# Semaphores for the constant loads (decode mask and head-diagonal mask) in the `finish` phase

A Trainium2 kernel in raw Bass, reviewed for correctness before it was run.

## The reference

~~~python
import jax, jax.numpy as jnp
from jax import lax
import numpy as np
D_MODEL = 1024
BATCH = 1
SEQ = 2048
DEPTH = 1
DEC_BATCH = 8
DEC_SEQ = 8
PAST_LEN = 2048
PAGE_SIZE = 128
HEAD_DIM = 64
HEADS_PER_GROUP = D_MODEL // 128
ATTN_GROUPS = ((128, 1), (512, 4), (2048, 16))
N_GROUPS = 3
ATTN_HEADS = N_GROUPS * HEADS_PER_GROUP
ATTN_QKV_WIDTH = ATTN_HEADS * HEAD_DIM
ATTN_WIDTH = HEADS_PER_GROUP * HEAD_DIM
ROPE_DIM = HEAD_DIM // 4
ROPE_THETA = 500000.0
BAND_BLOCK = 128
GLA_HEADS = 4
GLA_DK = D_MODEL // 16
GLA_DV = D_MODEL // 8
GLA_KEY_WIDTH = GLA_HEADS * GLA_DK
GLA_VAL_WIDTH = GLA_HEADS * GLA_DV
GLA_GATE_RANK = 16
GLA_TAU = 16.0
GLA_CHUNK = 64
NORM_EPS = 1e-6
IN_WIDTH = 3 * ATTN_QKV_WIDTH + ATTN_WIDTH + 2 * GLA_KEY_WIDTH + 2 * GLA_VAL_WIDTH + GLA_GATE_RANK + 2 * D_MODEL
kernel_name = "dilated_window_gla_hybrid_step"
def rms_norm(x, w):
    xf = x.astype(jnp.float32)
    y = xf * lax.rsqrt(jnp.mean(xf * xf, axis=-1, keepdims=True) + NORM_EPS)
    return (y * w.astype(jnp.float32)).astype(x.dtype)
def partial_rope(x, pos):
    half = ROPE_DIM // 2
    inv_freq = 1.0 / (ROPE_THETA ** (jnp.arange(half, dtype=jnp.float32) * (2.0 / ROPE_DIM)))
    ang = pos.astype(jnp.float32)[:, None] * inv_freq[None, :]
    cos = jnp.cos(ang)[:, None, :]
    sin = jnp.sin(ang)[:, None, :]
    xr = x[..., :ROPE_DIM].astype(jnp.float32)
    x1, x2 = xr[..., :half], xr[..., half:]
    rot = jnp.concatenate([x1 * cos - x2 * sin, x2 * cos + x1 * sin], axis=-1)
    return jnp.concatenate([rot.astype(x.dtype), x[..., ROPE_DIM:]], axis=-1)
def project_in(x, pos, ln_w, w_in, w_gla_a2, b_gla_a):
    B, S, _ = x.shape
    h = rms_norm(x, ln_w)
    proj = jnp.einsum('bsd,de->bse', h, w_in)
    widths = (ATTN_QKV_WIDTH, ATTN_QKV_WIDTH, ATTN_QKV_WIDTH, ATTN_WIDTH,
              GLA_KEY_WIDTH, GLA_KEY_WIDTH, GLA_VAL_WIDTH, GLA_VAL_WIDTH, GLA_GATE_RANK,
              D_MODEL, D_MODEL)
    splits = [int(c) for c in np.cumsum(widths)[:-1]]
    aq, ak, av, az, gq, gk, gv, gz, glr, mg_a, mg_b = jnp.split(proj, splits, axis=-1)
    aq = partial_rope(aq.reshape(B, S, ATTN_HEADS, HEAD_DIM), pos) * (HEAD_DIM ** -0.5)
    ak = partial_rope(ak.reshape(B, S, ATTN_HEADS, HEAD_DIM), pos)
    av = av.reshape(B, S, ATTN_HEADS, HEAD_DIM)
    gq = gq.reshape(B, S, GLA_HEADS, GLA_DK).astype(jnp.float32) * (GLA_DK ** -0.5)
    gk = gk.reshape(B, S, GLA_HEADS, GLA_DK).astype(jnp.float32)
    gv = gv.reshape(B, S, GLA_HEADS, GLA_DV).astype(jnp.float32)
    gate_pre = (jnp.einsum('bsr,rk->bsk', glr, w_gla_a2) + b_gla_a).astype(jnp.float32)
    log_a = (jax.nn.log_sigmoid(gate_pre) / GLA_TAU).reshape(B, S, GLA_HEADS, GLA_DK)
    return aq, ak, av, az, gq, gk, gv, log_a, gz, mg_a, mg_b
def dilated_window_attn_prompt(q, k, v, window, dilation):
    B, S, H, dh = q.shape
    L = S // dilation
    reach = window // dilation
    blk = BAND_BLOCK
    nblk = -(-L // blk)
    Lp = nblk * blk
    BD = B * dilation
    def to_residue_blocks(t):
        t = t.reshape(B, L, dilation, H, dh).transpose(0, 2, 1, 3, 4).reshape(BD, L, H, dh)
        t = jnp.pad(t, ((0, 0), (0, Lp - L), (0, 0), (0, 0)))
        return t.reshape(BD, nblk, blk, H, dh)
    def with_prev_block(t):
        prev = jnp.pad(t, ((0, 0), (1, 0), (0, 0), (0, 0), (0, 0)))[:, :-1]
        return jnp.concatenate([prev, t], axis=2)
    qb = to_residue_blocks(q)
    kk = with_prev_block(to_residue_blocks(k))
    vv = with_prev_block(to_residue_blocks(v))
    s = jnp.einsum('bnqhd,bnkhd->bnhqk', qb, kk).astype(jnp.float32)
    qi = jnp.arange(blk)[:, None] + blk
    ki = jnp.arange(2 * blk)[None, :]
    dist = qi - ki
    band = (dist >= 0) & (dist <= reach)
    inside = (jnp.arange(nblk)[:, None, None] > 0) | (ki[None] >= blk)
    mask = band[None] & inside
    s = jnp.where(mask[None, :, None], s, -jnp.inf)
    m = jnp.max(s, axis=-1, keepdims=True)
    p = jnp.exp(s - m)
    den = jnp.sum(p, axis=-1, keepdims=True)
    o = jnp.einsum('bnhqk,bnkhd->bnqhd', p / den, vv.astype(jnp.float32))
    lse = (m + jnp.log(den))[..., 0]
    o = o.reshape(BD, Lp, H, dh)[:, :L]
    lse = lse.transpose(0, 1, 3, 2).reshape(BD, Lp, H)[:, :L]
    o = o.reshape(B, dilation, L, H, dh).transpose(0, 2, 1, 3, 4).reshape(B, S, H, dh)
    lse = lse.reshape(B, dilation, L, H).transpose(0, 2, 1, 3).reshape(B, S, H)
    return o, lse
def dilated_window_attn_sample(q, k, v, kv_buf, window, dilation):
    DB, T, H, dh = q.shape
    W_len = kv_buf.shape[1]
    k_all = jnp.concatenate([kv_buf[:, :, 0].astype(k.dtype), k], axis=1)
    v_all = jnp.concatenate([kv_buf[:, :, 1].astype(v.dtype), v], axis=1)
    reach = window // dilation
    idx = W_len + jnp.arange(T)[:, None] - dilation * jnp.arange(reach + 1)[None, :]
    valid = idx >= 0
    idx = jnp.maximum(idx, 0)
    kg = k_all[:, idx]
    vg = v_all[:, idx]
    s = jnp.einsum('bthd,btrhd->bthr', q, kg).astype(jnp.float32)
    s = jnp.where(valid[None, :, None, :], s, -jnp.inf)
    m = jnp.max(s, axis=-1, keepdims=True)
    p = jnp.exp(s - m)
    den = jnp.sum(p, axis=-1, keepdims=True)
    o = jnp.einsum('bthr,btrhd->bthd', p / den, vg.astype(jnp.float32))
    lse = (m + jnp.log(den))[..., 0]
    return o, lse
def combine_groups(outs, lses):
    o = jnp.stack(outs, axis=0)
    w = jax.nn.softmax(jnp.stack(lses, axis=0), axis=0)
    comb = jnp.einsum('gbsh,gbshd->bshd', w, o)
    B, S = comb.shape[0], comb.shape[1]
    return comb.reshape(B, S, ATTN_WIDTH)
def gla_recurrence(q, k, v, log_a, s0, chunk):
    B, S, H, dk = q.shape
    dv = v.shape[-1]
    nc = S // chunk
    def to_chunks(t):
        return t.reshape(B, nc, chunk, H, t.shape[-1]).transpose(1, 0, 3, 2, 4)
    qc, kc, vc, gc = to_chunks(q), to_chunks(k), to_chunks(v), to_chunks(log_a)
    bc = jnp.cumsum(gc, axis=3)
    causal = jnp.tril(jnp.ones((chunk, chunk), dtype=bool))
    def step(state, inp):
        q_, k_, v_, b_ = inp
        b_last = b_[:, :, -1:, :]
        qe = q_ * jnp.exp(b_)
        ke = k_ * jnp.exp(-b_)
        att = jnp.where(causal, jnp.einsum('bhtk,bhsk->bhts', qe, ke), 0.0)
        o = jnp.einsum('bhts,bhsv->bhtv', att, v_) + jnp.einsum('bhtk,bhkv->bhtv', qe, state)
        kd = k_ * jnp.exp(b_last - b_)
        new_state = jnp.exp(b_last[:, :, 0, :, None]) * state + jnp.einsum('bhsk,bhsv->bhkv', kd, v_)
        return new_state, o
    s_fin, o = lax.scan(step, s0, (qc, kc, vc, bc))
    o = o.transpose(1, 0, 3, 2, 4).reshape(B, S, H, dv)
    return o, s_fin
def merge_out(x, o_attn, az, o_gla, gz, mg_a, mg_b, gla_norm_w, w_attn_out, w_gla_out, w_out):
    B, S, _ = x.shape
    o_gla = rms_norm(o_gla, gla_norm_w).reshape(B, S, GLA_VAL_WIDTH).astype(x.dtype)
    ya = jnp.einsum('bsc,cd->bsd', o_attn.astype(x.dtype) * jax.nn.silu(az), w_attn_out)
    yb = jnp.einsum('bsc,cd->bsd', o_gla * jax.nn.silu(gz), w_gla_out)
    mixed = jax.nn.sigmoid(mg_a) * ya + jax.nn.sigmoid(mg_b) * yb
    return x + jnp.einsum('bsd,de->bse', mixed, w_out)
def setup_inputs(seed: int = 0) -> dict:
    key = jax.random.key(seed)
    ks = jax.random.split(key, 16)
    f32 = jnp.float32
    w_lens = [min(w, PAST_LEN) for w, _ in ATTN_GROUPS]
    return {
        'x_prompt': jax.random.normal(ks[0], (BATCH, SEQ, D_MODEL), f32),
        'x_sample': jax.random.normal(ks[1], (DEC_BATCH, DEC_SEQ, D_MODEL), f32),
        'cache_kv_w128': jax.random.normal(ks[2], (DEPTH, DEC_BATCH, w_lens[0], 2, HEADS_PER_GROUP, HEAD_DIM), f32),
        'cache_kv_w512': jax.random.normal(ks[3], (DEPTH, DEC_BATCH, w_lens[1], 2, HEADS_PER_GROUP, HEAD_DIM), f32),
        'cache_kv_w2048': jax.random.normal(ks[4], (DEPTH, DEC_BATCH, w_lens[2], 2, HEADS_PER_GROUP, HEAD_DIM), f32),
        'state_gla': jax.random.normal(ks[5], (DEPTH, DEC_BATCH, GLA_HEADS, GLA_DK, GLA_DV), f32),
        'ln_w': 1.0 + 0.01 * jax.random.normal(ks[6], (DEPTH, D_MODEL), f32),
        'w_in': jax.random.normal(ks[7], (DEPTH, D_MODEL, IN_WIDTH), f32) * D_MODEL ** -0.5,
        'w_gla_a2': jax.random.normal(ks[8], (DEPTH, GLA_GATE_RANK, GLA_KEY_WIDTH), f32) * GLA_GATE_RANK ** -0.5,
        'b_gla_a': 0.1 * jax.random.normal(ks[9], (DEPTH, GLA_KEY_WIDTH), f32),
        'gla_norm_w': 1.0 + 0.01 * jax.random.normal(ks[10], (DEPTH, GLA_DV), f32),
        'w_attn_out': jax.random.normal(ks[11], (DEPTH, ATTN_WIDTH, D_MODEL), f32) * ATTN_WIDTH ** -0.5,
        'w_gla_out': jax.random.normal(ks[12], (DEPTH, GLA_VAL_WIDTH, D_MODEL), f32) * GLA_VAL_WIDTH ** -0.5,
        'w_out': jax.random.normal(ks[13], (DEPTH, D_MODEL, D_MODEL), f32) * D_MODEL ** -0.5,
        'final_norm_w': 1.0 + 0.01 * jax.random.normal(ks[14], (D_MODEL,), f32),
    }
def reference(x_prompt, x_sample, cache_kv_w128, cache_kv_w512, cache_kv_w2048, state_gla,
              ln_w, w_in, w_gla_a2, b_gla_a, gla_norm_w, w_attn_out, w_gla_out, w_out, final_norm_w):
    B, S, _ = x_prompt.shape
    DB, T, _ = x_sample.shape
    pos_p = jnp.arange(S, dtype=jnp.int32)
    pos_s = PAST_LEN + jnp.arange(T, dtype=jnp.int32)
    caches = (cache_kv_w128, cache_kv_w512, cache_kv_w2048)
    hp, hs = x_prompt, x_sample
    kv_p = [[] for _ in range(N_GROUPS)]
    kv_s = [[] for _ in range(N_GROUPS)]
    gla_p, gla_s = [], []
    for layer in range(DEPTH):
        aq, ak, av, az, gq, gk, gv, ga, gz, ma, mb = project_in(
            hp, pos_p, ln_w[layer], w_in[layer], w_gla_a2[layer], b_gla_a[layer])
        outs, lses = [], []
        for g, (win, dil) in enumerate(ATTN_GROUPS):
            hs_ = slice(g * HEADS_PER_GROUP, (g + 1) * HEADS_PER_GROUP)
            o, l = dilated_window_attn_prompt(aq[:, :, hs_], ak[:, :, hs_], av[:, :, hs_], win, dil)
            outs.append(o)
            lses.append(l)
            kv_p[g].append(jnp.stack([ak[:, :, hs_], av[:, :, hs_]], axis=2)[:, S - min(win, S):])
        o_attn = combine_groups(outs, lses)
        s0 = jnp.zeros((B, GLA_HEADS, GLA_DK, GLA_DV), jnp.float32)
        o_gla, s_fin = gla_recurrence(gq, gk, gv, ga, s0, min(GLA_CHUNK, S))
        gla_p.append(s_fin)
        hp = merge_out(hp, o_attn, az, o_gla, gz, ma, mb, gla_norm_w[layer],
                       w_attn_out[layer], w_gla_out[layer], w_out[layer])
        aq, ak, av, az, gq, gk, gv, ga, gz, ma, mb = project_in(
            hs, pos_s, ln_w[layer], w_in[layer], w_gla_a2[layer], b_gla_a[layer])
        outs, lses = [], []
        for g, (win, dil) in enumerate(ATTN_GROUPS):
            hs_ = slice(g * HEADS_PER_GROUP, (g + 1) * HEADS_PER_GROUP)
            o, l = dilated_window_attn_sample(aq[:, :, hs_], ak[:, :, hs_], av[:, :, hs_],
                                              caches[g][layer], win, dil)
            outs.append(o)
            lses.append(l)
            kv_s[g].append(jnp.stack([ak[:, :, hs_], av[:, :, hs_]], axis=2))
        o_attn = combine_groups(outs, lses)
        o_gla, s_new = gla_recurrence(gq, gk, gv, ga, state_gla[layer].astype(jnp.float32), T)
        gla_s.append(s_new)
        hs = merge_out(hs, o_attn, az, o_gla, gz, ma, mb, gla_norm_w[layer],
                       w_attn_out[layer], w_gla_out[layer], w_out[layer])
    y_prompt = rms_norm(hp, final_norm_w)
    y_sample = rms_norm(hs, final_norm_w)
    kv128_p, kv512_p, kv2048_p = (jnp.stack(kv_p[0]), jnp.stack(kv_p[1]), jnp.stack(kv_p[2]))
    kv128_s, kv512_s, kv2048_s = (jnp.stack(kv_s[0]), jnp.stack(kv_s[1]), jnp.stack(kv_s[2]))
    gla_prompt = jnp.stack(gla_p)
    gla_sample = jnp.stack(gla_s)
    return (y_prompt, y_sample, kv128_p, kv512_p, kv2048_p, gla_prompt, kv128_s, kv512_s, kv2048_s, gla_sample)
_drawn_inputs = setup_inputs
def setup_inputs(seed=0):
    import zlib
    import numpy as np
    out = dict(_drawn_inputs(seed))
    spreads = {}
    factors = {'cache_kv_w128': 3.84,
     'cache_kv_w512': 3.854,
     'cache_kv_w2048': 3.788,
     'ln_w': 3.761,
     'gla_norm_w': 8.0,
     'final_norm_w': 5.743}
    for name, (base, spread) in spreads.items():
        noise = np.random.default_rng([zlib.crc32(name.encode()), seed]).standard_normal(out[name].shape)
        drawn = base * np.exp(spread * noise) if base else spread * noise
        out[name] = __import__('jax').numpy.asarray(drawn.astype(out[name].dtype))
    for name, factor in factors.items():
        out[name] = (out[name] * factor).astype(out[name].dtype)
    return out
~~~

## The kernel before

This version failed with a semaphore race:

~~~text
SemaphoreRace: SP (I-22849) increments semaphore 108:e_const_in from 16 to 32 and is not ordered after DVE (I-25933)'s wait for it >= 16, which can be met by SP (I-22837) (incremented it to 16) and also by this update: on hardware the wait may pass after either.
~~~

Parts that the change does not touch are left out, as marked.

~~~python
from collections import namedtuple
from contextlib import ExitStack
import concourse.bass as bass
from concourse import mybir
F32 = mybir.dt.float32
F32R = mybir.dt.float32r
U32 = mybir.dt.uint32
ALU = mybir.AluOpType
ACT = mybir.ActivationFunctionType
AX_X = mybir.AxisListType.X
ds = bass.ds
D = 1024
SEQ = 2048
DB, T = 8, 8
NS = DB * T
TOK = SEQ + NS
P = 128
KC = D // P
NT = SEQ // P
CH = 512
HD = 64
NH = 8
HALF = 8
EPS = 1e-6
COL_AZ, COL_GQK, COL_GV, COL_GZ, COL_GLR, COL_MGA = 4608, 5120, 5632, 6144, 6656, 6672
RANK = 16
IN_W = 8720
N_ROPED, N_TM = 6, 16
TM_GV, TM_AZ, TM_GZ, TM_MG = 9, 10, 11, 12
TM_W = N_TM * CH
N_CHUNK = N_TM + 1
FM_GQ, FM_GK = 0, 256
LEAD = 8
WINDOWS = (128, 512, 2048)
GROUPS = ((1, 16), (4, 4), (16, 1))
UNITS = (1, 4, 8)
UNIT0 = (0, 1, 5)
NU = 13
TS_W = CH + RANK
def scope(nc):
    st = ExitStack()
    sems = []
    def sb(name, shape, dt=F32):
        return st.enter_context(nc.sbuf_tensor(name, shape, dt))
    def pb(name, shape, dt=F32):
        return st.enter_context(nc.psum_tensor(name, shape, dt))
    def sem(name):
        sems.append(nc.alloc_semaphore(name))
# ... lines 49 to 76 left out
NEG = -3.0e38
LOWEST = -3.4e38
OG_W = CH + 2 * NH
TPH = NT // 2
HTOK = TPH * P
GQK, GLR = N_TM, N_TM + 1
CHUNKS = ((7, 1, 4, 6, 0, 3, GQK, GLR, 9, 10, 11, 12, 13, 14, 15, 8, 2, 5),
          (8, 2, 5, 7, 1, 4, 6, 0, 3, GQK, GLR, 9, 10, 11, 12, 13, 14, 15))
W_RING, RAW_RING, STAGES, ACCS, X_RING = 12, 4, 4, 2, 3
# ... lines 86 to 105 left out
GH, GK, GV_W = 4, 64, 128
CHUNK = 64
TAU = 16.0
NP = GH // 2
GBLK = CH // P
# ... lines 111 to 148 left out
def project(nc, A, S, O, ident, sT, sn, gss):
    TMs, TSs, FMs, GLs, OG, OL, ST = S["tm"], S["ts"], S["fm"], S["gl"], S["og"], S["ol"], S["st"]
    slots, turns = plan_slots()
    NSLOT = len(slots)
# ... lines 153 to 175 left out
    PAIRS = KC * len(turns) // 2
# ... lines 177 to 179 left out
    NORM = list(range(TPH)) + [NT] + list(range(TPH, NT))
# ... lines 181 to 186 left out
    N_IT = len(items)
# ... lines 188 to 191 left out
    N_U = len(units)
# ... lines 193 to 225 left out
    with st:
# ... lines 227 to 242 left out
        cq = sb("b_cq", [P, 2, CH])
        mask = sb("c_mask", [P, 2 * P])
        c_st, c_sb, _, _ = scope(nc)
        with c_st:
# ... lines 247 to 274 left out
        p_qk = pb("c_p_qk", [P, CH])
        const_in, lnw_in = sem("a_const_in"), sem("a_lnw_in")
        x_in = [sem(f"a_x_in{k}") for k in range(X_RING)]
        sq_act = sem("a_sq_act")
# ... lines 279 to 340 left out
        with nc.Block() as block:
            @block.sync
            def _(sp):
                W = A["w_in"].rearrange("a (c p) e -> p (a c) e", p=P)
# ... lines 345 to 476 left out
                load_x(2)
                sp.dma_start(cs[:, :, :, :], A["rope"].rearrange("(t p) (a f) -> p t a f", p=P, a=2)).then_inc(const_in, 16)
                sp.dma_start(mask[:, :], A["masks"][:, 1, :]).then_inc(const_in, 16)
                for p in load_after[-1]:
                    load_pair(p)
# ... lines 482 to 726 left out
            def _(dve):
                V = nc.vector
# ... lines 729 to 812 left out
                def mask_and_max(x):
# ... lines 814 to 821 left out
                    for h in range(2):
                        hh = 2 * x.c + h
                        last = V.tensor_tensor_reduce(out=sm[:, x.u % 2, h, lo:], in0=p_s[:, h, lo:2 * P], in1=mask[:, lo:],
                                                      scale=-HD ** -0.5, scalar=-LOWEST, op0=ALU.add, op1=ALU.min,
                                                      accum_out=og[:, n % 2, CH + hh:CH + hh + 1])
# ... lines 827 to 936 left out
                for j in range(4, KC):
                    split_lo(j)
                dve.wait_ge(const_in, 32)
                for s in range(NSLOT):
                    if s >= 1 and s - 1 in add_no:
# ... lines 942 to 1152 left out
ROWS = 2 * T * NH
NPAIR = DB // 2
VSLOTS = 5
V_PER_PAIR = 7
def v_slot(n, g, b, c):
    return V_PER_PAIR * n + (0 if g == 0 else 1 + b if g == 1 else 3 + 2 * b + c // 4)
def finish(nc, A, S, O, ident, sT, wl, sn, gss):
    TMs, TSs, OG, OL, OA = S["tm"], S["ts"], S["og"], S["ol"], S["oa"]
    TILES = NT + 1
    G4 = D // 2 // P
    MAIN = 3 * NPAIR
# ... lines 1164 to 1193 left out
    w_raw = sb("w_raw", [P, 2, D])
    vn = sb("e_vn", [96, 2, CH])
    mask = sb("e_mask", [P, 3, P + T])
    diag = sb("e_diag", [P, CH])
    snT = sb("e_snT", [P, 3, NS])
    sn2 = sb("e_sn2", [P, 2, 3, T])
    s = sb("e_s", [P, 2, 3, P + T])
    mx = sb("e_mx", [P, NPAIR, 2, 3])
    nm = sb("e_nm", [P, NPAIR, 3])
    dn = sb("e_dn", [P, NPAIR, 3])
    lw = sb("e_lw", [P, NPAIR, 1])
    wg = sb("e_wg", [P, NPAIR, 3])
    wd = sb("e_wd", [P, NPAIR, 3])
    ds_ = sb("e_ds", [P, 2])
    pn = sb("e_pn", [P, 2, 3, 32])
    pnT = sb("e_pnT", [96, 2, P])
    pm0 = sb("e_pm0", [P, 2, ROWS])
    pm1 = sb("e_pm1", [P, 2, 2, 4 * 72])
    pm2 = sb("e_pm2", [P, 2, 2, 8 * 72])
    po = sb("e_po", [P, 3, CH])
    oa = sb("e_oa", [P, 2, HD])
    lse = sb("e_lse", [P, NT, 3, 2 * NH])
    low = sb("e_low", [P, NT, NH])
    gw = sb("w_gw", [P, 1])
    bank = [pb_first(f"e_bank{k}", [P, CH]) for k in range(3)]
    p_s = bank[0][:, 0:3 * P].rearrange("p (g t) -> p g t", g=3)
    p_p = bank[1][:, 0:3 * P].rearrange("p (g t) -> p g t", g=3)
    p_sn = bank[2][:, 0:3 * NS].rearrange("p (g t) -> p g t", g=3)
    p_pn = bank[2][0:96, 0:P]
    p_o = pb_first("e_p_o", [P, 2, CH])
    g_bank = [pb_first(f"g_bank{k}", [P, CH]) for k in range(3)]
    p_f = g_bank[0][:, 0:4 * NS].rearrange("p (c t) -> p c t", c=4)
    p_r = g_bank[0][0:RANK, 4 * NS:5 * NS]
    p_g = g_bank[0][:, 5 * NS:7 * NS].rearrange("p (a t) -> p a t", a=NP)
    p_att = [g_bank[1], g_bank[2]]
    p_go = g_bank[1][0:NS, :]
    p_u = [g_bank[2], g_bank[0]]
    first.close()
    sb = sb_then
    og = sb("f_og", [P, 2, 3, CH])
    ol = sb("f_ol", [P, 2, CH])
    gates = sb("f_gates", [P, 2, 2 * CH])
    bT_hi = sb("f_bT_hi", [P, 2, G4, P], F32R)
    bT_lo = sb("f_bT_lo", [P, 2, G4, P], F32R)
    fw = sb("f_fw", [P, D])
    gn = sb("f_gn", [P, 5, TILES * GH])
    fn = sb("f_fn", [P, 2, 6])
    wo_hi = sb("w_wo_hi", [P, KC, D], F32R)
    wo_lo = sb("w_wo_lo", [P, KC, D], F32R)
    m = sb("f_m", [P, 2, 2, D])
    x = sb("f_x", [P, 2, D])
    mT_hi = sb("f_mT_hi", [P, KC, P], F32R)
    mT_lo = sb("f_mT_lo", [P, KC, P], F32R)
    junk = sT[:, 0:2, :].rearrange("p a e -> p (a e)")
    wo_raw = (x[:, 0, :], x[:, 1, :], m[:, 1, 0, :], m[:, 1, 1, :])
    p_t = pb_then("f_p_t", [P, 2, CH])
    p_b = pb_then("f_p_b", [P, 2, D])
    p_z = pb_then("f_p_z", [P, D])
    vc_in = [sem(f"e_vc_in{k}") for k in range(VSLOTS)]
    vn_in = [sem("e_vn_in0"), sem("e_vn_in1")]
    const_in, lse_in, gw_in = sem("e_const_in"), sem("e_lse_in"), sem("w_gw_in")
    raw_in = [sem("w_raw_in0"), sem("w_raw_in1")]
    w_hi, w_lo = sem("w_hi"), sem("w_lo")
    cleared, chain, turns = sem("e_cleared"), sem("e_chain"), sem("e_turns")
    doubled, snT_done, snT_evacd = sem("e_doubled"), sem("e_snT_done"), sem("e_snT_evacd")
    sT_done, maxed, lowest = sem("e_sT_done"), sem("e_maxed"), sem("e_lowest")
    exp_done, wexp_done, p_ready = sem("e_exp_done"), sem("e_wexp_done"), sem("e_p_ready")
    pT_done, pm_done, pv_done, v_used = sem("e_pT_done"), sem("e_pm_done"), sem("e_pv_done"), sem("e_v_used")
    weighed, outed, out_ready = sem("e_weighed"), sem("e_outed"), sem("e_out_ready")
    oa_out = [sem("e_oa_out0"), sem("e_oa_out1")]
    lse_diff, lse_exp, wl_ready = sem("e_lse_diff"), sem("e_lse_exp"), sem("e_wl_ready")
    g_in, g_st_in, g_cleared = sem("g_in"), sem("g_st_in"), sem("g_cleared")
    g_t_done, g_t_evacd, g_g_done, g_z_done = sem("g_t_done"), sem("g_t_evacd"), sem("g_g_done"), sem("g_z_done")
    g_log, g_sum, g_e_ready, g_kd_ready = sem("g_log"), sem("g_sum"), sem("g_e_ready"), sem("g_kd_ready")
    g_qm_done, g_kdT_done, g_km_done = sem("g_qm_done"), sem("g_kdT_done"), sem("g_km_done")
    g_att_done, g_att_masked, g_o_done = sem("g_att_done"), sem("g_att_masked"), sem("g_o_done")
    g_o_evacd, g_squared, g_u_done, g_u_read = sem("g_o_evacd"), sem("g_squared"), sem("g_u_done"), sem("g_u_read")
    g_stored = sem("g_stored")
    fw_in = sem("f_fw_in")
    gates_in = [sem("f_gates_in0"), sem("f_gates_in1")]
    og_in = [sem("f_og_in0"), sem("f_og_in1")]
    ol_in = [sem("f_ol_in0"), sem("f_ol_in1")]
    m_in = [sem("f_m_in0"), sem("f_m_in1")]
    x_in = [sem("f_x_in0"), sem("f_x_in1")]
    wo_in = [sem(f"w_wo_in{k}") for k in range(4)]
    wo_hi_done, wo_lo_done = sem("w_wo_hi_done"), sem("w_wo_lo_done")
    stored = [sem("f_stored0"), sem("f_stored1")]
    gn_link, gn_ms, gn_root = sem("f_gn_link"), sem("f_gn_ms"), sem("f_gn_root")
    combined, ol_scaled, branched = sem("f_combined"), sem("f_ol_scaled"), sem("f_branched")
    t1_done, hi1_done, lo1_done, g1_done = sem("f_t1_done"), sem("f_hi1_done"), sem("f_lo1_done"), sem("f_g1_done")
    mixing, mixed = sem("f_mixing"), sem("f_mixed")
    t2_done, hi2_done, lo2_done, g2_done = sem("f_t2_done"), sem("f_hi2_done"), sem("f_lo2_done"), sem("f_g2_done")
    y_done, sq_done, fms_done, froot_done = sem("f_y_done"), sem("f_sq_done"), sem("f_fms_done"), sem("f_froot_done")
    fin, y_ready = sem("f_fin"), sem("f_y_ready")
    rows_of = lambda t: NS if t == NT else P
    tokens = lambda t: slice(t * P, t * P + rows_of(t))
    def gla_over(eng):
        eng.wait_ge(g_u_read, DB * NP)
        eng.wait_ge(g_squared, 1)
        eng.wait_ge(g_stored, 16 + 16 * GH)
    def sample_over(eng):
        eng.wait_ge(pv_done, MAIN)
        eng.wait_ge(out_ready, NPAIR)
        eng.wait_ge(w_lo, 2 * G4)
        eng.wait_ge(wl_ready, 1)
        for k in range(2):
            eng.wait_ge(oa_out[k], 16 * NPAIR // 2)
    def wb_piece(i):
        a, c = divmod(i, G4)
        src = A["w_gla_out" if a else "w_attn_out"].rearrange("a (c p) e -> p (a c) e", p=P)[:, c, :]
        return a, src, wb_hi[:, a, c, :], wb_lo[:, a, c, :]
    with keep, then, nc.Block() as block:
        @block.sync
        def _(sp):
            def load_v(w):
                n, r = divmod(w, V_PER_PAIR)
                if w >= VSLOTS:
                    sp.wait_ge(v_used, w - VSLOTS + 1)
                if r == 0:
                    src = A[f"cache_kv_w{WINDOWS[0]}"][0, 2 * n:2 * n + 2, :, 1, :, :].rearrange("b l h e -> l b (h e)")
                    dst = vc[:, w % VSLOTS, 0:2, :]
                elif r < 3:
                    src, dst = cached(A, 1, 2 * n + r - 1, 1), vc[:, w % VSLOTS, :, :]
                else:
                    b, c = divmod(r - 3, 2)
                    src, dst = cached(A, 2, 2 * n + b, 1)[:, 4 * c:4 * c + 4, :], vc[:, w % VSLOTS, :, :]
                sp.dma_start(dst, src).then_inc(vc_in[w % VSLOTS], 16)
            def load_vn(n):
                if n >= 2:
                    sp.wait_ge(pv_done, 3 * n - 3)
                for g in range(3):
                    sp.dma_start(vn[32 * g:32 * g + 2 * T, n % 2, :],
                                 TMs[SEQ + 2 * n * T:SEQ + 2 * (n + 1) * T, (6 + g) * CH:(7 + g) * CH]).then_inc(vn_in[n % 2], 16)
            def load_wb(i):
                if i >= 2:
                    sp.wait_ge(w_lo, i - 1)
                sp.dma_start(w_raw[:, i % 2, :], wb_piece(i)[1]).then_inc(raw_in[i % 2], 16)
            def load_branches(t):
                r = rows_of(t)
                if t >= 2:
                    sp.wait_ge(branched, 2 * t - 2)
                if t == NT:
                    sp.dma_start(og[0:r, t % 2, 0, :], OA.rearrange("(t h) e -> t (h e)", h=NH)).then_inc(og_in[t % 2], 16)
                else:
                    sp.dma_start(og[:, t % 2, :, :], OG[tokens(t), :, 0:CH]).then_inc(og_in[t % 2], 16)
                sp.dma_start(ol[0:r, t % 2, :], OL[tokens(t), :]).then_inc(ol_in[t % 2], 16)
                if t >= 2:
                    sp.wait_ge(t1_done, t - 1)
                sp.dma_start(gates[0:r, t % 2, :], TMs[tokens(t), TM_AZ * CH:TM_MG * CH]).then_inc(gates_in[t % 2], 16)
            def load_m(t):
                if t >= 2:
                    sp.wait_ge(t2_done, t - 1)
                sp.dma_start(m[0:rows_of(t), t % 2, :, :], TMs[tokens(t), TM_MG * CH:]).then_inc(m_in[t % 2], 16)
            def load_x(t):
                if t >= 2:
                    sp.wait_ge(stored[t % 2], 16 * (t // 2))
                src = A["x_sample"].rearrange("b t d -> (b t) d") if t == NT else A["x_prompt"][0, tokens(t), :]
                sp.dma_start(x[0:rows_of(t), t % 2, :], src).then_inc(x_in[t % 2], 16)
            for dst, src in ((g_raw[:, :], TSs), (g_wa[:, :], A["w_gla_a2"].rearrange("a r k -> (a r) k")),
                             (g_ba[:, :], A["b_gla_a"]), (g_v[:, :], TMs[SEQ:TOK, TM_GV * CH:(TM_GV + 1) * CH]),
                             (g_cmask[:, :], A["sample_mask"]), (g_bmask[:, :], A["batch_mask"])):
                sp.dma_start(dst, src).then_inc(g_in, 16)
            sp.dma_start(mask[:, :, :], A["dec_mask"]).then_inc(const_in, 16)
            load_v(0)
            load_v(1)
            load_v(2)
            load_vn(0)
            load_vn(1)
            load_v(3)
            load_v(4)
            sp.dma_start(diag[:, :], A["dec_diag"]).then_inc(const_in, 16)
            sp.dma_start(gw[:, :], A["gla_norm_w"].rearrange("a (p b) -> p (a b)", b=1)).then_inc(gw_in, 16)
            sp.wait_ge(g_cleared, 1)
            for h in range(GH):
                r, c = slice(GK * (h % 2), GK * (h % 2) + GK), slice(GV_W * (h % 2), GV_W * (h % 2) + GV_W)
                sp.dma_start(g_state[r, :, h // 2, c], A["state_gla"][0, :, h, :, :].rearrange("b k v -> k b v")
                             ).then_inc(g_st_in, 16)
            for g in range(3):
                sp.dma_start(lse[:, :, g, :], OG[:, g, CH:].rearrange("(t p) c -> p t c", p=P)).then_inc(lse_in, 16)
            load_wb(0)
            load_wb(1)
            for w in range(VSLOTS, V_PER_PAIR * NPAIR):
                load_v(w)
                if w in (9, 16):
                    load_vn((w - 9) // 7 + 2)
                if w >= 7 and w % 2 and (w - 7) // 2 < 6:
                    load_wb((w - 7) // 2 + 2)
                if w == 20:
                    sp.wait_ge(g_o_evacd, 1)
                    sp.dma_start(OL[SEQ:TOK, :], g_out[:, :]).then_inc(g_stored, 16)
                    sp.wait_ge(g_u_read, DB * NP)
                    for h in range(GH):
                        r, c = slice(GK * (h % 2), GK * (h % 2) + GK), slice(GV_W * (h % 2), GV_W * (h % 2) + GV_W)
                        sp.dma_start(O["gla_sample"][0, :, h, :, :].rearrange("b k v -> k b v"), g_state[r, :, h // 2, c]
                                     ).then_inc(g_stored, 16)
                if w == 24:
                    gla_over(sp)
                    load_branches(0)
                    load_branches(1)
            sp.dma_start(fw[:, :], A["final_norm_w"].rearrange("(a d) -> a d", a=1).to_broadcast([P, D])).then_inc(fw_in, 16)
            sample_over(sp)
            wo = A["w_out"].rearrange("a (c p) e -> p (a c) e", p=P)
            for c in range(KC):
                if c >= 4:
                    sp.wait_ge(wo_lo_done, c - 3)
                sp.dma_start(wo_raw[c % 4], wo[:, c, :]).then_inc(wo_in[c % 4], 16)
                if c == 3:
                    load_m(0)
            sp.wait_ge(wo_lo_done, KC)
            load_x(0)
            load_m(1)
            load_x(1)
            for t in range(2, TILES):
                load_branches(t)
                load_m(t)
                load_x(t)
            for k in range(2):
                sp.wait_ge(stored[k], 16 * len(range(k, TILES, 2)))
        @block.gpsimd
        def _(pool):
            nc.gpsimd.memset(pn[:, :, :, :], 0.0).then_inc(cleared, 1)
            nc.gpsimd.memset(pm1[:, :, :, :], 0.0).then_inc(cleared, 1)
            nc.gpsimd.memset(pm2[:, :, :, :], 0.0).then_inc(cleared, 1)
            nc.gpsimd.memset(g_state[:, :, :, :], 0.0).then_inc(g_cleared, 1)
            nc.gpsimd.memset(g_keep[:, :, :], 1.0).then_inc(g_cleared, 1)
            nc.gpsimd.memset(g_qm[:, :, :], 0.0).then_inc(g_cleared, 1)
            nc.gpsimd.memset(g_att[:, :, :, :], 0.0).then_inc(g_cleared, 1)
            pool.wait_ge(g_cleared, 4)
            nc.gpsimd.memset(g_keep[:, :, :].rearrange("p a (c t) -> p (a c) t", t=T)[:, :, 0:1], 0.0).then_inc(g_cleared, 1)
        @block.tensor
        def _(pe):
# ... lines 1425 to 1605 left out
        def _(act):
# ... lines 1607 to 1632 left out
            def split_wb_hi(i):
                a, _, hi, _ = wb_piece(i)
                act.wait_ge(raw_in[i % 2], 16 * (i // 2) + 16)
                if a:
                    act.wait_ge(gw_in, 16)
                    nc.scalar.activation(hi, w_raw[:, i % 2, :], ACT.Copy, scale=gw[:, 0:1]).then_inc(w_hi, 1)
                else:
# ... lines 1640 to 1736 left out
            for c in range(4):
                split_wo_hi(c)
            for t in range(TILES):
                if t + 1 < TILES:
                    split_hi1(t + 1)
                if t == 0:
                    for c in range(4, KC):
                        split_wo_hi(c)
                if t + 2 < TILES:
                    scale_ol(t + 2)
                split_hi2(t)
                if t >= 1:
                    final(t - 1)
                    store(t - 1)
            final(TILES - 1)
            store(TILES - 1)
        @block.vector
        def _(dve):
            V = nc.vector
            link = Chain(dve, chain, 0)
            def softmax(n):
                k = n % 2
                for b in range(2):
                    last = V.tensor_copy(sn2[64 * b:64 * b + 64, k, :, :],
                                         snT[64 * b:64 * b + 64, :, (2 * n + b) * T:(2 * n + b + 1) * T])
                link(last)
                if n >= 2:
                    dve.wait_ge(pT_done, n - 1)
                dve.wait_ge(sT_done, n + 1)
                for g in range(3):
                    dve.sem_inc(turns, 1)
                    V.tensor_tensor_reduce(out=s[:, k, g, 0:P], in0=p_s[:, g, :], in1=mask[:, g, 0:P],
                                           scale=HD ** -0.5, scalar=LOWEST, op0=ALU.add, op1=ALU.max,
                                           accum_out=mx[:, n, 0, g:g + 1])
                    last = V.tensor_tensor_reduce(out=s[:, k, g, P:], in0=sn2[:, k, g, :], in1=mask[:, g, P:],
                                                  scale=HD ** -0.5, scalar=LOWEST, op0=ALU.add, op1=ALU.max,
                                                  accum_out=mx[:, n, 1, g:g + 1])
                link(last)
                link(V.tensor_tensor(nm[:, n, :], mx[:, n, 0, :], mx[:, n, 1, :], ALU.max))
                V.tensor_scalar(nm[:, n, :], nm[:, n, :], -1.0, None, ALU.mult).then_inc(maxed, 1)
                dve.wait_ge(maxed, n + 1)
                link(V.tensor_reduce(lw[:, n, :], nm[:, n, :], AX_X, ALU.min))
                V.tensor_scalar(wd[:, n, :], nm[:, n, :], -1.0, lw[:, n, 0:1], ALU.mult, ALU.add).then_inc(lowest, 1)
            def place(n):
                k = n % 2
                dve.wait_ge(exp_done, n + 1)
                if n >= 2:
                    dve.wait_ge(pT_done, n - 1)
                dve.wait_ge(cleared, 3)
                for b in range(2):
                    last = V.tensor_copy(pn[64 * b:64 * b + 64, k, :, T * b:T * b + T], s[64 * b:64 * b + 64, k, :, P:])
                last.then_inc(p_ready, 1)
            def weights(n):
                dve.wait_ge(wexp_done, n + 1)
                link(V.tensor_tensor(wd[:, n, :], wg[:, n, :], dn[:, n, :], ALU.mult))
                link(V.tensor_reduce(ds_[:, 0:1], wd[:, n, :], AX_X, ALU.add))
                link(V.reciprocal(ds_[:, 1:2], ds_[:, 0:1]))
                link(V.tensor_scalar(wg[:, n, :], wg[:, n, :], ds_[:, 1:2], None, ALU.mult))
            def output(n, g):
                dve.wait_ge(pv_done, 3 * n + g + 1)
                dve.wait_ge(const_in, 32)
                V.scalar_tensor_tensor(out=po[:, g, :], in0=p_o[:, (3 * n + g) % 2, :], scalar=wg[:, n, g:g + 1],
                                       in1=diag[:, :], op0=ALU.mult, op1=ALU.mult).then_inc(outed, 1)
                if g < 2:
                    return
                dve.wait_ge(outed, 3 * n + 3)
                if n >= 2:
                    dve.wait_ge(oa_out[n % 2], 16 * (n // 2))
                V.tensor_reduce(oa[:, n % 2, :], po[:, :, :].rearrange("p g (h e) -> p e (g h)", h=NH), AX_X, ALU.add
                                ).then_inc(out_ready, 1)
                dve.wait_ge(out_ready, n + 1)
            def lse_diffs():
                dve.wait_ge(lse_in, 48)
                lse_m = lse[:, :, :, 0:NH]
                link(V.tensor_tensor(low[:, :, :], lse_m[:, :, 0, :], lse_m[:, :, 1, :], ALU.min))
                link(V.tensor_tensor(low[:, :, :], low[:, :, :], lse_m[:, :, 2, :], ALU.min))
                V.tensor_tensor(wl, low[:, :, :].unsqueeze(2).to_broadcast([P, NT, 3, NH]), lse_m,
                                ALU.subtract).then_inc(lse_diff, 1)
            def lse_weights():
                lse_m, lse_d = lse[:, :, :, 0:NH], lse[:, :, :, NH:]
                dve.wait_ge(lse_exp, 1)
                link(V.tensor_tensor(lse_d, lse_d, wl, ALU.mult))
                link(V.tensor_tensor(low[:, :, :], lse_d[:, :, 0, :], lse_d[:, :, 1, :], ALU.add))
                link(V.tensor_tensor(low[:, :, :], low[:, :, :], lse_d[:, :, 2, :], ALU.add))
                link(V.reciprocal(lse_m[:, :, 0, :], low[:, :, :]))
                V.tensor_tensor(wl, wl, lse_m[:, :, 0:1, :].to_broadcast([P, NT, 3, NH]), ALU.mult).then_inc(wl_ready, 1)
            def split_wb_lo(i):
                a, _, hi, lo = wb_piece(i)
                dve.wait_ge(w_hi, i + 1)
                raw = w_raw[:, i % 2, :]
                if a:
                    V.scalar_tensor_tensor(out=lo, in0=raw, scalar=gw[:, 0:1], in1=hi.bitcast(F32), op0=ALU.mult,
                                           op1=ALU.subtract).then_inc(w_lo, 1)
                else:
                    V.tensor_tensor(lo, raw, hi.bitcast(F32), ALU.subtract).then_inc(w_lo, 1)
            def gla_signs():
                dve.wait_ge(g_g_done, 1)
                for a in range(NP):
                    last = V.tensor_scalar(g_z[:, a, :], p_g[:, a, :], g_ba[:, a:a + 1], None, ALU.add)
                last.then_inc(g_z_done, 1)
                dve.wait_ge(g_z_done, 1)
                V.scalar_tensor_tensor(out=g_e[:, :, :], in0=g_z[:, :, :], scalar=-1.0, in1=g_z[:, :, :], op0=ALU.mult,
                                       op1=ALU.min).then_inc(g_log, 1)
            def gla_sums():
                flat = lambda y: y[:, :, :].rearrange("p a t -> p (a t)")
                chunks = lambda y: y[:, :, :].rearrange("p a (c t) -> p (a c) t", t=T)
                dve.wait_ge(g_log, 3)
                dve.wait_ge(g_cleared, 5)
                V.scalar_tensor_tensor(out=g_z[:, :, :], in0=g_z[:, :, :], scalar=0.0, in1=g_e[:, :, :], op0=ALU.min,
                                       op1=ALU.subtract).then_inc(g_log, 1)
                dve.wait_ge(g_log, 4)
                V.tensor_tensor_scan(flat(g_b), flat(g_keep), flat(g_z), 0.0, ALU.mult, ALU.add).then_inc(g_sum, 1)
                dve.wait_ge(g_sum, 1)
                V.tensor_tensor(chunks(g_e), chunks(g_b), chunks(g_b)[:, :, T - 1:T].to_broadcast([P, NP * DB, T]),
                                ALU.subtract).then_inc(g_sum, 1)
            def gla_scale():
                dve.wait_ge(g_e_ready, 4)
                V.scalar_tensor_tensor(out=g_qe[:, :, :], in0=g_f[:, 0:2, :], scalar=GK ** -0.5, in1=g_eb[:, 0, :, :],
                                       op0=ALU.mult, op1=ALU.mult)
                V.tensor_tensor(g_ke[:, :, :], g_f[:, 2:4, :], g_eb[:, 1, :, :], ALU.mult)
                V.tensor_tensor(g_kd[:, :, :], g_f[:, 2:4, :], g_eb[:, 2, :, :], ALU.mult).then_inc(g_kd_ready, 1)
# ... lines 1858 to 1883 left out
                gla_over(dve)
                V.tensor_scalar(g[0], gss[:, :], 1.0 / GV_W, EPS, ALU.mult, ALU.add).then_inc(gn_ms, 1)
                dve.wait_ge(gn_root, 1)
                step = Chain(dve, gn_link, 0)
                step(V.reciprocal(g[2], g[1]))
                step(V.tensor_tensor(g[3], g[2], g[2], ALU.mult))
                step(V.tensor_tensor(g[3], g[3], g[0], ALU.mult))
                step(V.tensor_scalar(g[3], g[3], -0.5, 1.5, ALU.mult, ALU.add))
                step(V.tensor_tensor(g[4], g[2], g[3], ALU.mult))
            def branches(t):
                r = rows_of(t)
                dve.wait_ge(og_in[t % 2], 16 * (t // 2) + 16)
                if t < NT:
                    step = Chain(dve, combined, 3 * t)
                    sums = og[:, t % 2, :, :].rearrange("p g (h e) -> p g h e", h=NH)
                    step(V.tensor_tensor(sums, sums, wl[:, t, :, :].unsqueeze(3).to_broadcast([P, 3, NH, HD]), ALU.mult))
                    step(V.tensor_tensor(og[:, t % 2, 0, :], og[:, t % 2, 0, :], og[:, t % 2, 1, :], ALU.add))
                    step(V.tensor_tensor(og[:, t % 2, 0, :], og[:, t % 2, 0, :], og[:, t % 2, 2, :], ALU.add))
                dve.wait_ge(gates_in[t % 2], 16 * (t // 2) + 16)
                g = gates[0:r, t % 2, :]
                V.tensor_tensor(g[:, 0:CH], g[:, 0:CH], og[0:r, t % 2, 0, :], ALU.mult).then_inc(branched, 1)
                dve.wait_ge(ol_scaled, t + 1)
                V.tensor_tensor(g[:, CH:], g[:, CH:], ol[0:r, t % 2, :], ALU.mult).then_inc(branched, 1)
            def split_wo_lo(c):
                dve.wait_ge(wo_hi_done, c + 1)
                V.tensor_tensor(wo_lo[:, c, :], wo_raw[c % 4], wo_hi[:, c, :].bitcast(F32), ALU.subtract).then_inc(wo_lo_done, 1)
            def split_lo1(t):
                r = rows_of(t)
                dve.wait_ge(hi1_done, t + 1)
                V.tensor_tensor(bT_lo[:, :, :, 0:r], p_t[:, :, :].rearrange("p a (c t) -> p a c t", c=G4)[:, :, :, 0:r],
                                bT_hi[:, :, :, 0:r].bitcast(F32), ALU.subtract).then_inc(lo1_done, 1)
            def split_lo2(t):
                r = rows_of(t)
                dve.wait_ge(hi2_done, t + 1)
                V.tensor_tensor(mT_lo[:, :, 0:r], p_t[:, :, :].rearrange("p a (c t) -> p (a c) t", c=4)[:, :, 0:r],
                                mT_hi[:, :, 0:r].bitcast(F32), ALU.subtract).then_inc(lo2_done, 1)
            def mix(t):
                y = m[0:rows_of(t), t % 2, :, :]
                dve.wait_ge(m_in[t % 2], 16 * (t // 2) + 16)
                dve.wait_ge(g1_done, t + 1)
                V.tensor_tensor(y, y, p_b[0:rows_of(t), :, :], ALU.mult).then_inc(mixing, 1)
                dve.wait_ge(mixing, t + 1)
                V.tensor_tensor(y[:, 0, :], y[:, 0, :], y[:, 1, :], ALU.add).then_inc(mixed, 1)
            def residual(t):
                r = rows_of(t)
                dve.wait_ge(g2_done, t + 1)
                dve.wait_ge(x_in[t % 2], 16 * (t // 2) + 16)
                V.tensor_tensor(x[0:r, t % 2, :], x[0:r, t % 2, :], p_z[0:r, :], ALU.add).then_inc(y_done, 1)
            def final(t):
                r = rows_of(t)
                f = [fn[0:r, t % 2, j:j + 1] for j in range(6)]
                dve.wait_ge(sq_done, t + 1)
                V.tensor_scalar(f[1], f[0], 1.0 / D, EPS, ALU.mult, ALU.add).then_inc(fms_done, 1)
                dve.wait_ge(froot_done, t + 1)
                rsqrt_steps(nc, dve, fin, 4 * t, f)
                dve.wait_ge(fw_in, 16)
                V.scalar_tensor_tensor(out=x[0:r, t % 2, :], in0=x[0:r, t % 2, :], scalar=f[2], in1=fw[0:r, :],
                                       op0=ALU.mult, op1=ALU.mult).then_inc(y_ready, 1)
            V.tensor_copy(sn[:, :, 1, :], sn[:, :, 0, :]).then_inc(doubled, 1)
            link(V.memset(gss[NS:P, NT * GH:], 1.0))
            dve.wait_ge(const_in, 16)
            dve.wait_ge(snT_done, 1)
            V.tensor_copy(snT[:, :, :], p_sn).then_inc(snT_evacd, 1)
            dve.wait_ge(snT_evacd, 1)
            softmax(0)
            softmax(1)
            place(0)
            gla_signs()
            weights(0)
            place(1)
            weights(1)
            gla_sums()
            output(0, 0)
            gla_scale()
            lse_diffs()
            output(0, 1)
            gla_masks()
            softmax(2)
            split_wb_lo(0)
            split_wb_lo(1)
            output(0, 2)
            lse_weights()
            split_wb_lo(2)
            output(1, 0)
            softmax(3)
            place(2)
            weights(2)
            for n in range(4):
                gla_advance(n)
            split_wb_lo(3)
            output(1, 1)
            split_wb_lo(4)
            for n in range(4, 8):
                gla_advance(n)
            output(1, 2)
            place(3)
            weights(3)
            split_wb_lo(5)
            output(2, 0)
            for n in range(8, 10):
                gla_advance(n)
            split_wb_lo(6)
            output(2, 1)
            for n in range(10, DB * NP):
                gla_advance(n)
            split_wb_lo(7)
            gn_steps()
            output(2, 2)
            branches(0)
            output(3, 0)
            output(3, 1)
            branches(1)
            output(3, 2)
            split_lo1(0)
            for c in range(4):
                split_wo_lo(c)
            for t in range(TILES):
                if t == 0:
                    for c in range(4, 6):
                        split_wo_lo(c)
                mix(t)
# ... lines 2005 to 2018 left out
def decoder_step(nc, A, O):
    S = {name: nc.dram_tensor(name, shape, F32, kind="Internal").ap()
# ... lines 2021 to 2038 left out
_OUTS = [("y_prompt", (1, SEQ, D)), ("y_sample", (DB, T, D))] + \
# ... lines 2040 to 2043 left out
_INS = ["x_prompt", "x_sample", "cache_kv_w128", "cache_kv_w512", "cache_kv_w2048", "state_gla", "ln_w", "w_in",
        "w_gla_a2", "b_gla_a", "gla_norm_w", "w_attn_out", "w_gla_out", "w_out", "final_norm_w"]
def _constants():
# ... lines 2047 to 2059 left out
    seen = np.stack([np.concatenate([k >= tok, j <= tok], 1),
                     np.concatenate([k >= tok // 4, (j == tok) | (j == tok - 4)], 1),
                     np.concatenate([k >= 0 * tok, j == tok], 1)], axis=1)
    dec_mask = np.where(seen, 0.0, NEG).astype(np.float32)
    dec_diag = (np.arange(CH)[None, :] // HD == np.arange(ROWS)[:, None] % NH).astype(np.float32)
    n = np.arange(NS)
    sample_mask = ((n[None, :] >= n[:, None]) & (n[None, :] // T == n[:, None] // T)).astype(np.uint32)
    batch_mask = (n[:, None] // T == np.arange(DB)[None, :]).astype(np.float32)
    return {"rope": rope, "ident": np.eye(P, dtype=np.float32), "masks": masks, "chunk_mask": chunk_mask,
            "dec_mask": dec_mask, "dec_diag": dec_diag, "sample_mask": sample_mask, "batch_mask": batch_mask}
def kernel(**inputs):
    import numpy as np
# ... lines 2072 to 2078 left out
    for name, a in [(n, inputs[n]) for n in _INS] + sorted(_constants().items()):
        a = np.ascontiguousarray(a)
        arrays["in_" + name] = a
        A[name] = nc.dram_tensor("in_" + name, a.shape, mybir.dt.from_np(a.dtype), kind="ExternalInput").ap()
    O = {name: nc.dram_tensor("out_" + name, shape, F32, kind="ExternalOutput").ap() for name, shape in _OUTS}
# ... lines 2084 to 2087 left out
~~~

## The change

The `finish` phase loads two constants on the SP queue under `const_in`. The sample attention mask is needed by the first softmax, and the head-diagonal mask is needed only when the first attention output leaves PSUM. The change gives each load its own semaphore, `mask_in` and `diag_in`. VectorE can then start the softmax once the mask has landed, while the diagonal still arrives behind the first value-cache loads. Each wait now names exactly the transfer it depends on.

~~~diff
--- before.py
+++ after.py
@@ -1250,9 +1250,9 @@
     p_b = pb_then("f_p_b", [P, 2, D])
     p_z = pb_then("f_p_z", [P, D])
     vc_in = [sem(f"e_vc_in{k}") for k in range(VSLOTS)]
     vn_in = [sem("e_vn_in0"), sem("e_vn_in1")]
-    const_in, lse_in, gw_in = sem("e_const_in"), sem("e_lse_in"), sem("w_gw_in")
+    mask_in, diag_in, lse_in, gw_in = sem("e_mask_in"), sem("e_diag_in"), sem("e_lse_in"), sem("w_gw_in")
     raw_in = [sem("w_raw_in0"), sem("w_raw_in1")]
     w_hi, w_lo = sem("w_hi"), sem("w_lo")
     cleared, chain, turns = sem("e_cleared"), sem("e_chain"), sem("e_turns")
     doubled, snT_done, snT_evacd = sem("e_doubled"), sem("e_snT_done"), sem("e_snT_evacd")
@@ -1352,17 +1352,17 @@
             for dst, src in ((g_raw[:, :], TSs), (g_wa[:, :], A["w_gla_a2"].rearrange("a r k -> (a r) k")),
                              (g_ba[:, :], A["b_gla_a"]), (g_v[:, :], TMs[SEQ:TOK, TM_GV * CH:(TM_GV + 1) * CH]),
                              (g_cmask[:, :], A["sample_mask"]), (g_bmask[:, :], A["batch_mask"])):
                 sp.dma_start(dst, src).then_inc(g_in, 16)
-            sp.dma_start(mask[:, :, :], A["dec_mask"]).then_inc(const_in, 16)
+            sp.dma_start(mask[:, :, :], A["dec_mask"]).then_inc(mask_in, 16)
             load_v(0)
             load_v(1)
             load_v(2)
             load_vn(0)
             load_vn(1)
             load_v(3)
             load_v(4)
-            sp.dma_start(diag[:, :], A["dec_diag"]).then_inc(const_in, 16)
+            sp.dma_start(diag[:, :], A["dec_diag"]).then_inc(diag_in, 16)
             sp.dma_start(gw[:, :], A["gla_norm_w"].rearrange("a (p b) -> p (a b)", b=1)).then_inc(gw_in, 16)
             sp.wait_ge(g_cleared, 1)
             for h in range(GH):
                 r, c = slice(GK * (h % 2), GK * (h % 2) + GK), slice(GV_W * (h % 2), GV_W * (h % 2) + GV_W)
@@ -1793,9 +1793,9 @@
                 link(V.reciprocal(ds_[:, 1:2], ds_[:, 0:1]))
                 link(V.tensor_scalar(wg[:, n, :], wg[:, n, :], ds_[:, 1:2], None, ALU.mult))
             def output(n, g):
                 dve.wait_ge(pv_done, 3 * n + g + 1)
-                dve.wait_ge(const_in, 32)
+                dve.wait_ge(diag_in, 16)
                 V.scalar_tensor_tensor(out=po[:, g, :], in0=p_o[:, (3 * n + g) % 2, :], scalar=wg[:, n, g:g + 1],
                                        in1=diag[:, :], op0=ALU.mult, op1=ALU.mult).then_inc(outed, 1)
                 if g < 2:
                     return
@@ -1940,9 +1940,9 @@
                 V.scalar_tensor_tensor(out=x[0:r, t % 2, :], in0=x[0:r, t % 2, :], scalar=f[2], in1=fw[0:r, :],
                                        op0=ALU.mult, op1=ALU.mult).then_inc(y_ready, 1)
             V.tensor_copy(sn[:, :, 1, :], sn[:, :, 0, :]).then_inc(doubled, 1)
             link(V.memset(gss[NS:P, NT * GH:], 1.0))
-            dve.wait_ge(const_in, 16)
+            dve.wait_ge(mask_in, 16)
             dve.wait_ge(snT_done, 1)
             V.tensor_copy(snT[:, :, :], p_sn).then_inc(snT_evacd, 1)
             dve.wait_ge(snT_evacd, 1)
             softmax(0)
~~~

## The check

The check is the build for the chip, then a run in the instruction-level simulator with its race detector on. The run must end, and the outputs must be finite and agree with the reference within bounds. The ways it can end:

A. it passes
B. a data race: two accesses to the same memory (SBUF, PSUM or DRAM) that nothing orders, a PSUM bank conflict among them
C. a semaphore race: a wait that different increments can meet, or an increment or clear that is not ordered with a wait and can change what the wait sees
D. deadlock or hang: instructions wait on each other for ever, whether the build finds the cycle, the simulator stops, or the run times out
E. NaN or inf turns up in an output or on the way
F. wrong values: finite, but they differ from the reference by more than the check allows
G. a read of memory that was never written or still holds another tile's data, or an access out of bounds
H. the build refuses the kernel: no space, an operand or instruction that the hardware rules do not allow, or a check of the builder such as low-precision accumulation
I. the chip stops the program with an error

## The review, before the run

**The reported race.** Two SP DMAs added 16 each to `const_in`, and VectorE waited for 16 and later for 32. The Trainium skill's DMA page says that two DMAs in flight on one semaphore can satisfy a wait before the intended data has landed. After the change `mask_in` has one producer, `sp.dma_start(mask[:, :, :], A["dec_mask"]).then_inc(mask_in, 16)`, and ends at 16. `diag_in` likewise has one producer and ends at 16. No second update can meet either wait.

**Readers.** In the visible code `mask` is read only in `softmax`, and `dve.wait_ge(mask_in, 16)` precedes `softmax(0)` on the same engine. `diag` is read only in `output`, behind `dve.wait_ge(diag_in, 16)`. That wait repeats 12 times against a value that stays at 16, so it passes every time after the first.

**Names and count.** The uses of `const_in` shown in `finish` are one allocation, two increments and two waits, and all are replaced. `project` keeps its own local `const_in` with two increments and one full wait of 32. A use in the omitted PE or ACT code would be a NameError. No reason for one appears, since neither engine is seen to use these tiles. One more semaphore moves the last number from roughly 201 to 202, below 256.

**Other shared DMA semaphores.**
- `lse_in`: three loads, one wait of 48. Safe.
- `g_stored`: 16 + 64, and the waits shown ask for the full 80. Safe.
- `raw_in`: reloading slot i waits for `w_lo >= i-1`, which follows `w_hi` and ACT's wait on `raw_in`. Safe.
- `og_in`, `ol_in`, `gates_in`: the load for t waits for `branched >= 2t-2`. That follows VectorE's waits for t-2 and, through `ol_scaled`, ACT's scaling of `ol`. Safe.
- `x_in`, `wo_in`: reloads wait on `stored` and `wo_lo_done`, which lie behind the earlier waits. Safe.
- `m_in`: the reload waits for `t2_done`, behind `mix`. Safe from what is shown.
- `g_in` (six loads), `g_st_in` (four) and `vn_in` (three per pair): the waits are in omitted code. A partial wait there would be the same kind of fault.

**SP order and hangs.** The first five value loads have no wait.
- At w=7, `load_wb(2)` needs `w_lo >= 1`. VectorE reaches `split_wb_lo(0)` after `output(0, 1)`, which needs only value items 0 to 2.
- At w=15, `load_wb(6)` needs `w_lo >= 5`. VectorE first needs items 8 and 9 and raw pieces 3 and 4, issued at w=9 and w=11.
- At w=17, `load_wb(7)` needs `w_lo >= 6`, behind `output(1, 2)` and item 13, already issued.
- At w=20, `g_u_read >= 16` follows `output(2, 1)` (items up to 16) and `split_wb_lo(6)` (raw piece issued at w=15).
- `branches(0)` needs loads issued at w=24, which need `v_used >= 20`. Item 19 belongs to pair 2, group 2, whose products `output(2, 2)` already awaited.

No cycle appears, and the change adds no new wait.

**Buffers and numerics.** Addresses, shapes and instruction order are unchanged. `po` is rewritten only after `out_ready`. `wg`, `wd` and `nm` pass through `link` or a counted semaphore. Values do not depend on the split.

**Least trust.** The earlier run stopped near the start of `finish`, so that report does not vouch for later code. The omitted PE and ACT sections hold the PSUM handover from `e_bank`, `e_p_o` and `g_bank` to `f_p_t`, `f_p_b` and `f_p_z`. They also hold the waits on `vn_in` and `g_in`. A second fault there would surface now.

A 72%, B 7%, C 8%, D 4%, E 1%, F 4%, G 2%, H 1%, I 1%.

Forecast: A.

## The result

The version deadlocked.

~~~text
DeadlockException: Deadlock detected!
simulate(): machine quiescent with 8 timeline(s) still parked — deadlock:
  core 0 I-22975: parked on SemWait { wait: SyncWait { sync_type: semaphore, id: 179, ant_name: Some("f_stored0"), wait_mode: sem_ge_imm, wait_value: Some(16), wait_reg: None }, receive_overhead_ns: 0 }
  core 0 I-23689: parked on SemWait { wait: SyncWait { sync_type: semaphore, id: 186, ant_name: Some("f_branched"), wait_mode: sem_ge_imm, wait_value: Some(8), wait_reg: None }, receive_overhead_ns: 12 }
  core 0 I-25636: parked on SemWait { wait: SyncWait { sync_type: semaphore, id: 168, ant_name: Some("f_ol_in1"), wait_mode: sem_ge_imm, wait_value: Some(32), wait_reg: None }, receive_overhead_ns: 4 }
  core 0 I-26328: parked on SemWait { wait: SyncWait { sync_type: semaphore, id: 166, ant_name: Some("f_og_in1"), wait_mode: sem_ge_imm, wait_value: Some(32), wait_reg: None }, receive_overhead_ns: 7 }
  core 0 I-26330: parked on DeviceAcquire { device: Engine { engine: DVE, component: WAIT_STAGE }, role: OTHER, parts: DeviceParts { mask: 65535, mode: 0 } }
  core 0 I-26332: parked on DeviceAcquire { device: Engine { engine: DVE, component: WAIT_STAGE }, role: OTHER, parts: DeviceParts { mask: 65535, mode: 0 } }
  core 0 I-26334: parked on DeviceAcquire { device: Engine { engine: DVE, component: WAIT_STAGE }, role: OTHER, parts: DeviceParts { mask: 65535, mode: 0 } }
  core 0 I-26896: parked on SemWait { wait: SyncWait { sync_type: semaphore, id: 96, ant_name: Some("barrier_Pool_Activation_PE_DVE_SP_gather"), wait_mode: sem_ge_imm, wait_value: Some(4), wait_reg: None }, receive_overhead_ns: 8 }
  Core 0: SP waits for ACT, ACT waits for SP.
  Core 0: SP is stuck at I-22975 (DMACopy, kernel.py:1351): f_stored0 (Sem179) is 0 and must be >= 16. ACT I-25649 (DMACopy, kernel.py:1705) would add 16, but comes 9 instructions after I-25636, where ACT is stuck; 8 more instructions would add to it.
  Core 0: ACT is stuck at I-25636 (EventSemaphore, just before kernel.py:1672): f_ol_in1 (Sem168) is 16 and must be >= 32. SP I-22978 (DMACopy, kernel.py:1339) would add 16, but comes 2 instructions after I-22975, where SP is stuck; 6 more instructions would add to it.
  Core 0: PL is stuck at I-26896 (EventSemaphore, just before kernel.py:52): barrier_Pool_Activation_PE_DVE_SP_gather (Sem96) is 0 and must be >= 4. ACT I-26887 (Drain, just after kernel.py:1705) would add 1, but comes 198 instructions after I-25636, where ACT is stuck; 11 more instructions would add to it.
[cut]
~~~

## The repair

A later version passed the same check. Against the failing version:

~~~diff
--- before.py
+++ after.py
@@ -1397,21 +1397,23 @@
                 if c >= 4:
                     sp.wait_ge(wo_lo_done, c - 3)
                 sp.dma_start(wo_raw[c % 4], wo[:, c, :]).then_inc(wo_in[c % 4], 16)
                 if c == 3:
                     load_m(0)
             sp.wait_ge(wo_lo_done, KC)
             load_x(0)
             load_m(1)
             load_x(1)
+            load_branches(2)
             for t in range(2, TILES):
-                load_branches(t)
                 load_m(t)
+                if t + 1 < TILES:
+                    load_branches(t + 1)
                 load_x(t)
             for k in range(2):
                 sp.wait_ge(stored[k], 16 * len(range(k, TILES, 2)))
         @block.gpsimd
         def _(pool):
             nc.gpsimd.memset(pn[:, :, :, :], 0.0).then_inc(cleared, 1)
             nc.gpsimd.memset(pm1[:, :, :, :], 0.0).then_inc(cleared, 1)
             nc.gpsimd.memset(pm2[:, :, :, :], 0.0).then_inc(cleared, 1)
             nc.gpsimd.memset(g_state[:, :, :, :], 0.0).then_inc(g_cleared, 1)
~~~

## Why

The deadlock lies in lines the change did not touch. It sits in the steady loop of `finish`, between the SP load order and the ACT order of scaling and storing.

SP, in code order. After `load_x(0)`, `load_m(1)` and `load_x(1)` it runs `for t in range(2, TILES):` with `load_branches(t)`, `load_m(t)`, `load_x(t)`. The slots of `x` alternate, so `load_x(t)` first executes `sp.wait_ge(stored[t % 2], 16 * (t // 2))`. For t=2 that is `stored[0] >= 16`, which means tile 0 has been stored. The `ol` load of tile 3 is in `load_branches(3)`, which comes in the next trip, after `load_x(2)`.

ACT, in code order. Trip t runs `split_hi1(t + 1)`, `scale_ol(t + 2)`, `split_hi2(t)`, then `final(t - 1)` and `store(t - 1)`. In trip 1, `scale_ol(3)` therefore stands before `store(0)`. The body of `scale_ol` is left out, but the tool gives its wait. Tile 3 is the second tile in slot 1, so `f_ol_in1` must reach 32, and it stands at 16 from tile 1.

So SP waits at `load_x(2)` for `store(0)`, which ACT issues after `scale_ol(3)`. ACT waits at `scale_ol(3)` for the `ol` load in `load_branches(3)`, which SP issues after `load_x(2)`. Neither can move.

The counts agree. `f_stored0` has one pending store plus "8 more", which are the nine even tiles of 17. `f_ol_in1` has one pending load plus "6 more", which are tiles 3, 5, …, 15. Trip 0 of ACT passes because `scale_ol(2)` needs `load_branches(2)`, and that precedes `load_x(2)` on SP.

The remaining parked entries follow from the cycle. `f_og_in1 >= 32` is the wait of `branches(3)` on VectorE. `f_branched >= 8` needs both increments of `branches(3)`. Pool is at the closing barrier.

For t from 2 to 15, SP's trip t waits at `load_x(t)` for `store(t - 2)`. ACT issues that store in its trip t-1, after `scale_ol(t + 1)`. The branches of tile t+1 must therefore be loaded before `load_x(t)`.

The repair does exactly that. `load_branches(2)` moves ahead of the loop, and `load_branches(t + 1)` is placed before `load_x(t)`. Dropping `load_branches(t)` and adding the guard `if t + 1 < TILES:` keep each tile from 2 to 16 loaded once.

The waits inside `load_branches` are unchanged, so the slots keep their protection. For tile 3 they ask for `branched >= 4` and `t1_done >= 2`, which concern tiles 0 and 1. No wait was removed or weakened; the new order breaks the cycle, and the repaired version passed. Every line of the repair belongs to this reordering.

Splitting `const_in` did not create the cycle. The SP loop and the ACT loop were the same in the earlier version, whose run ended with a race report about an earlier part of `finish`. The evidence does not show that version reaching the loop. It also does not settle whether moving the stores instead would have worked; that was not run.

## On a chip

It would hang on a chip too, because the cycle follows from the order of two instruction streams and not from timing. The Trainium skill's page "Debugging Trainium Hangs" names an unsatisfiable set of semaphore waits as a cause of kernel hangs. The cycle itself rests on the code and the tool message, since no chip run is shown.

## The review in hindsight

The review gave D 4% and closed the hang question with "No cycle appears, and the change adds no new wait." Its walk of SP ended at the loads issued at w=24, before the loop over `t` began.

For the loads of that loop it checked their semaphores for races: "`x_in`, `wo_in`: reloads wait on `stored` and `wo_lo_done`, which lie behind the earlier waits. Safe." It did not check whether the awaited store can be reached.

The printed code was enough to doubt this. ACT's loop has `scale_ol(t + 2)` ahead of `store(t - 1)`. SP's loop has `load_x(t)` ahead of the next trip's `load_branches`, and `load_x` waits on `stored`. The review itself said that ACT's scaling reads `ol`. Setting t=2 on SP against t=1 on ACT shows the circle, although the body of `scale_ol` is left out.

The review rightly found the semaphore split sound. It also rightly said that the earlier report does not vouch for later code. It then placed its doubt on the left-out sections instead of this printed loop.

## What to carry to other kernels

When a fix removes the first reported fault, read the code behind it as unchecked, since the earlier run may never have reached it. For a software pipeline, write the loop orders of the loading and the storing engine side by side and trace the first steady trips. If the consumer takes tile t+2 before it stores tile t-1, the loader must issue that input before any load that waits for that store. A wait that guards a buffer correctly against overwriting can still close a cycle.
